# Splitting the early AdaLN weight loads between two borrowed tiles, and the matmul loop that consumes them

A Trainium2 kernel in Tile, reviewed for correctness before it was run.

## The reference

~~~python
import jax
import jax.numpy as jnp
from jax import lax
import numpy as np
D_MODEL = 1024
BATCH = 1
SEQ = 256
DEPTH = 2
GRID_W = 64
CTX_LEN = 256
CHUNK = 64
N_MIXERS = 2
RET_HEADS = 4
RET_QK = D_MODEL
RET_V = 2 * D_MODEL
RET_DK = RET_QK // RET_HEADS
RET_DV = RET_V // RET_HEADS
RET_IN = 2 * RET_QK + 2 * RET_V
GLA_HEADS = 4
GLA_K = D_MODEL // 2
GLA_V = D_MODEL
GLA_DK = GLA_K // GLA_HEADS
GLA_DV = GLA_V // GLA_HEADS
GLA_GATE_RANK = 16
GLA_TAU = 16.0
GLA_IN = 2 * GLA_K + 2 * GLA_V + 2 * GLA_GATE_RANK
D_FF = ((8 * D_MODEL // 3 + 255) // 256) * 256
N_EXPERTS = 8
TOP_K = 2
D_FF_EXPERT = 7 * D_MODEL // 2
ROPE_BASE = 10000.0
EPS = 1e-6
N_RET = (DEPTH + 1) // 2
N_GLA = DEPTH // 2
kernel_name = 'hybrid_retention_gla_moe_prefix_dit'
def rmsnorm(x, g):
    xf = x.astype(jnp.float32)
    y = xf * lax.rsqrt(jnp.mean(xf * xf, axis=-1, keepdims=True) + EPS)
    return (y * g.astype(jnp.float32)).astype(x.dtype)
def flip(t):
    return jnp.flip(t, axis=1)
def to_chunks(t):
    b, l, h, d = t.shape
    return t.reshape(b, l // CHUNK, CHUNK, h, d).transpose(1, 0, 3, 2, 4)
def from_chunks(t):
    n, b, h, c, d = t.shape
    return t.transpose(1, 0, 3, 2, 4).reshape(b, n * c, h, d)
def rope_1d(t, pos):
    half = t.shape[-1] // 2
    freqs = ROPE_BASE ** (-jnp.arange(half, dtype=jnp.float32) / half)
    ang = pos[:, None] * freqs[None, :]
    cos = jnp.cos(ang)[None, :, None, :].astype(t.dtype)
    sin = jnp.sin(ang)[None, :, None, :].astype(t.dtype)
    t1, t2 = t[..., :half], t[..., half:]
    return jnp.concatenate([t1 * cos - t2 * sin, t1 * sin + t2 * cos], axis=-1)
def rope_axial(t):
    length = t.shape[1]
    rows = length // GRID_W
    row = jnp.broadcast_to(jnp.arange(rows, dtype=jnp.float32)[:, None], (rows, GRID_W)).reshape(length)
    col = jnp.broadcast_to(jnp.arange(GRID_W, dtype=jnp.float32)[None, :], (rows, GRID_W)).reshape(length)
    half = t.shape[-1] // 2
    return jnp.concatenate([rope_1d(t[..., :half], row), rope_1d(t[..., half:], col)], axis=-1)
def retention_scan(q, k, v, log_gamma, state0):
    pos = jnp.arange(CHUNK, dtype=jnp.float32)
    lg = log_gamma.astype(jnp.float32)
    diff = pos[:, None] - pos[None, :]
    dmat = jnp.where(diff >= 0, jnp.exp(lg[:, None, None] * jnp.maximum(diff, 0.0)), 0.0)
    q_decay = jnp.exp(lg[:, None] * (pos + 1.0))[:, :, None]
    k_decay = jnp.exp(lg[:, None] * (CHUNK - 1.0 - pos))[:, :, None]
    chunk_decay = jnp.exp(lg * CHUNK)[:, None, None]
    def step(s, inp):
        qc, kc, vc = inp
        scores = jnp.einsum('bhid,bhjd->bhij', qc, kc) * dmat
        o = jnp.einsum('bhij,bhjv->bhiv', scores, vc) + jnp.einsum('bhid,bhdv->bhiv', qc * q_decay, s)
        s = s * chunk_decay + jnp.einsum('bhjd,bhjv->bhdv', kc * k_decay, vc)
        return s, o
    s, o = lax.scan(step, state0, (to_chunks(q), to_chunks(k), to_chunks(v)))
    return from_chunks(o), s
def retention_state(k, v, log_gamma):
    length = k.shape[1]
    t = jnp.arange(length, dtype=jnp.float32)
    w = jnp.exp(log_gamma.astype(jnp.float32)[None, :] * (length - 1.0 - t)[:, None])
    return jnp.einsum('blhd,blhv->bhdv', k * w[None, :, :, None], v).astype(jnp.float32)
def gla_scan(q, k, v, log_a, state0):
    causal = jnp.tril(jnp.ones((CHUNK, CHUNK), dtype=bool))[:, :, None]
    def step(s, inp):
        qc, kc, vc, gc = inp
        b = jnp.cumsum(gc, axis=2)
        rel = jnp.where(causal, b[:, :, :, None, :] - b[:, :, None, :, :], -jnp.inf)
        scores = jnp.einsum('bhjd,bhid,bhjid->bhji', qc, kc, jnp.exp(rel))
        o = jnp.einsum('bhji,bhiv->bhjv', scores, vc) + jnp.einsum('bhjd,bhdv->bhjv', qc * jnp.exp(b), s)
        b_last = b[:, :, -1:, :]
        s = s * jnp.exp(b_last)[:, :, 0, :, None] + jnp.einsum('bhid,bhiv->bhdv', kc * jnp.exp(b_last - b), vc)
        return s, o
    s, o = lax.scan(step, state0, (to_chunks(q), to_chunks(k), to_chunks(v), to_chunks(log_a)))
    return from_chunks(o), s
def gla_state(k, v, log_a):
    b = jnp.cumsum(log_a, axis=1)
    return jnp.einsum('blhd,blhv->bhdv', k * jnp.exp(b[:, -1:] - b), v).astype(jnp.float32)
def retention_mixer(h_ctx, h_lat, w_in, log_decay, gn_w, gn_b, w_out, with_ctx_out):
    batch = h_lat.shape[0]
    log_gamma = -jnp.exp(log_decay.astype(jnp.float32))
    qs = RET_QK + RET_V
    def query_side(p):
        b, l, _ = p.shape
        return p[..., :RET_QK].reshape(b, l, RET_HEADS, RET_DK), p[..., RET_QK:]
    def state_side(p):
        b, l, _ = p.shape
        k = p[..., :RET_QK].reshape(b, l, RET_HEADS, RET_DK) * (RET_DK ** -0.5)
        return k, p[..., RET_QK:].reshape(b, l, RET_HEADS, RET_DV)
    def finish(o, g):
        b, l = o.shape[:2]
        mu = jnp.mean(o, axis=-1, keepdims=True)
        var = jnp.mean(jnp.square(o - mu), axis=-1, keepdims=True)
        o = ((o - mu) * lax.rsqrt(var + EPS)).reshape(b, l, RET_V)
        o = (o * gn_w.astype(jnp.float32) + gn_b.astype(jnp.float32)).astype(g.dtype)
        return (o * jax.nn.silu(g)) @ w_out
    zeros = jnp.zeros((batch, RET_HEADS, RET_DK, RET_DV), jnp.float32)
    p_lat = h_lat @ w_in
    ql, gl = query_side(p_lat[..., :qs])
    kl, vl = state_side(p_lat[..., qs:])
    ql, kl = rope_axial(ql), rope_axial(kl)
    if with_ctx_out:
        p_ctx = h_ctx @ w_in
        qc, gc = query_side(p_ctx[..., :qs])
        kc, vc = state_side(p_ctx[..., qs:])
        oc_f, s_f = retention_scan(qc, kc, vc, log_gamma[0], zeros)
        oc_b, s_b = retention_scan(flip(qc), flip(kc), flip(vc), log_gamma[1], zeros)
        out_ctx = finish(oc_f + flip(oc_b), gc)
    else:
        kc, vc = state_side(h_ctx @ w_in[:, qs:])
        s_f = retention_state(kc, vc, log_gamma[0])
        s_b = retention_state(flip(kc), flip(vc), log_gamma[1])
        out_ctx = None
    ol_f, _ = retention_scan(ql, kl, vl, log_gamma[0], s_f)
    ol_b, _ = retention_scan(flip(ql), flip(kl), flip(vl), log_gamma[1], s_b)
    out_lat = finish(ol_f + flip(ol_b), gl)
    return out_lat, out_ctx
def gla_log_gate(a, w_up, b):
    z = (a @ w_up + b).astype(jnp.float32)
    return (jax.nn.log_sigmoid(z) / GLA_TAU).reshape(a.shape[0], a.shape[1], GLA_HEADS, GLA_DK)
def gla_mixer(h_ctx, h_lat, w_in, w_gate_up, b_gate, norm_g, w_out, with_ctx_out):
    batch = h_lat.shape[0]
    qs = GLA_K + GLA_V
    def query_side(p):
        b, l, _ = p.shape
        q = p[..., :GLA_K].reshape(b, l, GLA_HEADS, GLA_DK) * (GLA_DK ** -0.5)
        return q, p[..., GLA_K:]
    def state_side(p):
        b, l, _ = p.shape
        k = p[..., :GLA_K].reshape(b, l, GLA_HEADS, GLA_DK)
        v = p[..., GLA_K:GLA_K + GLA_V].reshape(b, l, GLA_HEADS, GLA_DV)
        a_f = p[..., GLA_K + GLA_V:GLA_K + GLA_V + GLA_GATE_RANK]
        a_b = p[..., GLA_K + GLA_V + GLA_GATE_RANK:]
        return k, v, gla_log_gate(a_f, w_gate_up[0], b_gate[0]), gla_log_gate(a_b, w_gate_up[1], b_gate[1])
    def finish(o, r):
        b, l = o.shape[:2]
        o = o * lax.rsqrt(jnp.mean(o * o, axis=-1, keepdims=True) + EPS)
        o = (o.reshape(b, l, GLA_V) * norm_g.astype(jnp.float32)).astype(r.dtype)
        return (o * jax.nn.silu(r)) @ w_out
    zeros = jnp.zeros((batch, GLA_HEADS, GLA_DK, GLA_DV), jnp.float32)
    p_lat = h_lat @ w_in
    ql, rl = query_side(p_lat[..., :qs])
    kl, vl, laf_l, lab_l = state_side(p_lat[..., qs:])
    if with_ctx_out:
        p_ctx = h_ctx @ w_in
        qc, rc = query_side(p_ctx[..., :qs])
        kc, vc, laf_c, lab_c = state_side(p_ctx[..., qs:])
        oc_f, s_f = gla_scan(qc, kc, vc, laf_c, zeros)
        oc_b, s_b = gla_scan(flip(qc), flip(kc), flip(vc), flip(lab_c), zeros)
        out_ctx = finish(oc_f + flip(oc_b), rc)
    else:
        kc, vc, laf_c, lab_c = state_side(h_ctx @ w_in[:, qs:])
        s_f = gla_state(kc, vc, laf_c)
        s_b = gla_state(flip(kc), flip(vc), flip(lab_c))
        out_ctx = None
    ol_f, _ = gla_scan(ql, kl, vl, laf_l, s_f)
    ol_b, _ = gla_scan(flip(ql), flip(kl), flip(vl), flip(lab_l), s_b)
    out_lat = finish(ol_f + flip(ol_b), rl)
    return out_lat, out_ctx
def swiglu(h, w_gate, w_up, w_down):
    return (jax.nn.silu(h @ w_gate) * (h @ w_up)) @ w_down
def moe_swiglu(h, w_router, w_gate, w_up, w_down):
    logits = (h @ w_router).astype(jnp.float32)
    top_vals, top_idx = lax.top_k(logits, TOP_K)
    top_w = jax.nn.softmax(top_vals, axis=-1)
    gates = jnp.sum(jax.nn.one_hot(top_idx, N_EXPERTS, dtype=jnp.float32) * top_w[..., None], axis=-2)
    out = jnp.zeros_like(h)
    for e in range(N_EXPERTS):
        out = out + gates[..., e:e + 1].astype(h.dtype) * swiglu(h, w_gate[e], w_up[e], w_down[e])
    return out
def setup_inputs(seed: int = 0) -> dict:
    key = jax.random.key(seed)
    keys = iter(jax.random.split(key, 32))
    f32 = jnp.float32
    d = D_MODEL
    def nrm(shape, scale):
        return jax.random.normal(next(keys), shape, f32) * scale
    base_decay = jnp.log(-jnp.log1p(-(2.0 ** (-5.0 - jnp.arange(RET_HEADS, dtype=f32)))))
    return {
        'x': nrm((BATCH, SEQ, d), 1.0),
        'c': nrm((BATCH, d), 1.0),
        'ctx': nrm((BATCH, CTX_LEN, d), 1.0),
        'c_ctx': nrm((d,), 1.0),
        'ada_w': nrm((DEPTH, d, 6 * d), 0.5 * d ** -0.5),
        'ada_b': nrm((DEPTH, 6 * d), 0.02),
        'norm_mix_g': 1.0 + nrm((DEPTH, d), 0.02),
        'norm_ffn_g': 1.0 + nrm((DEPTH, d), 0.02),
        'final_g': 1.0 + nrm((d,), 0.02),
        'ret_w_in': nrm((N_RET, d, RET_IN), d ** -0.5),
        'ret_log_decay': base_decay[None, None, :] + nrm((N_RET, 2, RET_HEADS), 0.1),
        'ret_gn_w': 1.0 + nrm((N_RET, RET_V), 0.02),
        'ret_gn_b': nrm((N_RET, RET_V), 0.02),
        'ret_w_out': nrm((N_RET, RET_V, d), RET_V ** -0.5),
        'gla_w_in': nrm((N_GLA, d, GLA_IN), d ** -0.5),
        'gla_w_gate_up': nrm((N_GLA, 2, GLA_GATE_RANK, GLA_K), GLA_GATE_RANK ** -0.5),
        'gla_b_gate': nrm((N_GLA, 2, GLA_K), 0.1),
        'gla_norm_g': 1.0 + nrm((N_GLA, GLA_V), 0.02),
        'gla_w_out': nrm((N_GLA, GLA_V, d), GLA_V ** -0.5),
        'ffn_w_gate': nrm((N_RET, d, D_FF), d ** -0.5),
        'ffn_w_up': nrm((N_RET, d, D_FF), d ** -0.5),
        'ffn_w_down': nrm((N_RET, D_FF, d), D_FF ** -0.5),
        'moe_w_router': nrm((N_GLA, d, N_EXPERTS), d ** -0.5),
        'moe_w_gate': nrm((N_GLA, N_EXPERTS, d, D_FF_EXPERT), d ** -0.5),
        'moe_w_up': nrm((N_GLA, N_EXPERTS, d, D_FF_EXPERT), d ** -0.5),
        'moe_w_down': nrm((N_GLA, N_EXPERTS, D_FF_EXPERT, d), D_FF_EXPERT ** -0.5),
    }
def reference(x, c, ctx, c_ctx, ada_w, ada_b, norm_mix_g, norm_ffn_g, final_g,
              ret_w_in, ret_log_decay, ret_gn_w, ret_gn_b, ret_w_out,
              gla_w_in, gla_w_gate_up, gla_b_gate, gla_norm_g, gla_w_out,
              ffn_w_gate, ffn_w_up, ffn_w_down,
              moe_w_router, moe_w_gate, moe_w_up, moe_w_down):
    lat, cx = x, ctx
    silu_c = jax.nn.silu(c)
    silu_cc = jax.nn.silu(c_ctx)
    for i in range(DEPTH):
        last = i == DEPTH - 1
        j = i // N_MIXERS
        mod_l = (silu_c @ ada_w[i] + ada_b[i])[:, None, :]
        mod_c = (silu_cc @ ada_w[i] + ada_b[i])[None, None, :]
        sh1_l, sc1_l, g1_l, sh2_l, sc2_l, g2_l = jnp.split(mod_l, 6, axis=-1)
        sh1_c, sc1_c, g1_c, sh2_c, sc2_c, g2_c = jnp.split(mod_c, 6, axis=-1)
        h_l = rmsnorm(lat, norm_mix_g[i]) * (1.0 + sc1_l) + sh1_l
        h_c = rmsnorm(cx, norm_mix_g[i]) * (1.0 + sc1_c) + sh1_c
        if i % N_MIXERS == 0:
            mix_l, mix_c = retention_mixer(h_c, h_l, ret_w_in[j], ret_log_decay[j], ret_gn_w[j],
                                           ret_gn_b[j], ret_w_out[j], not last)
        else:
            mix_l, mix_c = gla_mixer(h_c, h_l, gla_w_in[j], gla_w_gate_up[j], gla_b_gate[j],
                                     gla_norm_g[j], gla_w_out[j], not last)
        lat = lat + g1_l * mix_l.astype(lat.dtype)
        if not last:
            cx = cx + g1_c * mix_c.astype(cx.dtype)
        h_l = rmsnorm(lat, norm_ffn_g[i]) * (1.0 + sc2_l) + sh2_l
        if last:
            n_c = 0
            h_all = h_l
        else:
            n_c = cx.shape[1]
            h_c = rmsnorm(cx, norm_ffn_g[i]) * (1.0 + sc2_c) + sh2_c
            h_all = jnp.concatenate([h_c, h_l], axis=1)
        if i % 2 == 0:
            f = swiglu(h_all, ffn_w_gate[j], ffn_w_up[j], ffn_w_down[j])
        else:
            f = moe_swiglu(h_all, moe_w_router[j], moe_w_gate[j], moe_w_up[j], moe_w_down[j])
        lat = lat + g2_l * f[:, n_c:].astype(lat.dtype)
        if not last:
            cx = cx + g2_c * f[:, :n_c].astype(cx.dtype)
    return rmsnorm(lat, final_g)
_drawn_inputs = setup_inputs
def setup_inputs(seed=0):
    import zlib
    import numpy as np
    out = dict(_drawn_inputs(seed))
    spreads = {}
    factors = {'norm_mix_g': 3.826,
     'norm_ffn_g': 4.301,
     'final_g': 3.003,
     'ret_gn_w': 8.0,
     'ret_gn_b': 8.0,
     'gla_b_gate': 5.438,
     'gla_norm_g': 8.0}
    for name, (base, spread) in spreads.items():
        noise = np.random.default_rng([zlib.crc32(name.encode()), seed]).standard_normal(out[name].shape)
        drawn = base * np.exp(spread * noise) if base else spread * noise
        out[name] = jnp.asarray(drawn.astype(out[name].dtype))
    for name, factor in factors.items():
        out[name] = (out[name] * factor).astype(out[name].dtype)
    return out
~~~

## The kernel before

This version passed the check below.

Parts that the change does not touch are left out, as marked.

~~~python
from contextlib import ExitStack
from itertools import chain, cycle
import concourse.bass as bass
import concourse.tile as tile
from concourse import mybir
from concourse._compat import with_exitstack
F32 = mybir.dt.float32
F32R = mybir.dt.float32r
AF = mybir.ActivationFunctionType
OP = mybir.AluOpType
P = 128
D = 1024
KT = D // P
NTOK = 512
DFF = 2816
EPS = 1e-6
HALVES = (slice(0, 512), slice(512, 1024))
BLOCKS = (slice(0, 512), slice(512, 768), slice(768, 1024))
BUFS = {"raw": 4, "wlo": 3, "whi": 3}
STREAMS = ((0, slice(256, 512)), (1, slice(0, 256)))
@with_exitstack
def tile_hybrid(ctx: ExitStack, tc: tile.TileContext, a, out):
    nc = tc.nc
    cp = ctx.enter_context(tc.tile_pool(name="cp", bufs=1))
    wp = ctx.enter_context(tc.tile_pool(name="wp", bufs=3))
    state = {"pieces": 2}
    def gap(pool, nbytes):
        pool.tile([P, nbytes // 4], F32, name=f"gap{state.setdefault('gaps', 0)}", bufs=1)
# ... lines 29 to 34 left out
    def slot(kind, dt=F32R):
        where = next(state["plan"][kind]) if "plan" in state else "a"
        if where == "b":
            return state["more"].tile([P, 2048], dt, tag="more", name=kind + "2", bufs=3)
        if where == "a":
            return wp.tile([P, 2048], dt, tag=kind, name=kind, bufs=BUFS[kind])
        return where()
    def wraw(src, cuts=None):
        k = src.shape[1]
        v = slot("raw", F32)[:, :k * src.shape[2]].rearrange("p (k n) -> p k n", k=k)
        with held(state.get("queue", ())):
            for ns in cuts or (slice(0, src.shape[2]),):
                i = nc.sync.dma_start(v[:, :, ns], src[:, :, ns])
        if "queue" in state:
            state["queue"] = [i.ins]
        return v
    def wsplit(src, lo_engine=nc.vector, cuts=None):
        if state.get("ready"):
            return state["ready"].pop(0)
        raw = wraw(src, cuts)
        k, n = src.shape[1:]
        hi, lo = (slot(kind)[:, :k * n].rearrange("p (k n) -> p k n", k=k) for kind in ("whi", "wlo"))
        with held():
            step = k // state["pieces"]
            for ns in cuts or (slice(0, n),):
                for ks in (slice(i, i + step) for i in range(0, k, step)):
                    state["split"] = nc.scalar.copy(hi[:, ks, ns], raw[:, ks, ns])
                    state["lost"] = lo_engine.tensor_tensor(lo[:, ks, ns], raw[:, ks, ns], hi[:, ks, ns].bitcast(F32), OP.subtract)
        return hi, lo
    def rows(w, r0, nr, c0, ncol):
        return w[r0:r0 + nr, c0:c0 + ncol].rearrange("(k p) n -> p k n", p=P)
    def mm3(ps, lh, ll, rh, rl, first, last):
        nc.tensor.matmul(ps, lh, rh, start=first, stop=False)
# ... lines 68 to 70 left out
    tp = ctx.enter_context(tc.tile_pool(name="tp", bufs=3))
    pro = ExitStack()
    pr = pro.enter_context(tc.tile_pool(name="pr", bufs=1, reuse_waits="tile"))
    tokens = [pr.tile([P, 2, D], F32, name=n) for n in ("tok_ctx", "tok_lat")]
    base = cp.tile([P, 257], F32, name="base")
    junk = pr.tile([P, D], F32, name="junk")
    small = pr.tile([P, 256], F32, name="small")
    vec, adab = small[:, 0:128], small[0:96, 128:256]
    nc.vector.memset(vec, 0.0)
    nc.sync.dma_start(vec[0:8, :], a["c"].rearrange("o (r p) -> (o r) p", p=P))
    nc.scalar.dma_start(vec[8:16, :], a["c_ctx"].rearrange("(r p) -> r p", p=P))
    nc.sync.dma_start(base, a["k_base"])
    nc.sync.dma_start(tokens[0], a["ctx"][0].rearrange("(t p) n -> p t n", p=P))
    nc.sync.dma_start(tokens[1], a["x"][0].rearrange("(t p) n -> p t n", p=P))
    nc.scalar.dma_start(adab, a["ada_b"].rearrange("l (r p) -> (l r) p", p=P))
    nc.scalar.dma_start(vec[16:32, :], a["norm_mix_g"].rearrange("l (r p) -> (l r) p", p=P))
    nc.gpsimd.dma_start(vec[32:48, :], a["norm_ffn_g"].rearrange("l (r p) -> (l r) p", p=P))
    nc.gpsimd.dma_start(vec[48:64, :], a["ret_gn_w"].rearrange("l (r p) -> (l r) p", p=P))
    nc.gpsimd.dma_start(vec[64:80, :], a["ret_gn_b"].rearrange("l (r p) -> (l r) p", p=P))
    nc.gpsimd.dma_start(vec[80:88, :], a["gla_norm_g"].rearrange("l (r p) -> (l r) p", p=P))
    ld = cp.tile([P, 2, 4], F32, name="ld")
    nc.scalar.dma_start(ld, a["ret_log_decay"][0].unsqueeze(0).to_broadcast([P, 2, 4]))
    ident = base[:, 0:128]
    fold = base[:, 128:256]
    one = cp.tile([P, 1], F32, name="one")
    nc.vector.memset(one, 1.0)
    ones = one.to_broadcast([P, P])
    inv = cp.tile([P, 1], F32, name="inv")
    nc.vector.memset(inv, 1.0 / D)
    epsc = cp.tile([P, 1], F32, name="epsc")
    nc.vector.memset(epsc, EPS)
    spare1 = cp.tile([P, 1], F32, name="spare1")
    act = ExitStack()
    ap = act.enter_context(tc.tile_pool(name="ap", bufs=1, side="right", reuse_waits="tile"))
    xs = [ap.tile([P, KT, 256], F32, tag=f"x{i}", name=f"x{i}") for i in range(2)]
    hh = ap.tile([P, KT, NTOK], F32R, name="hh")
    hl = ap.tile([P, KT, NTOK], F32R, tag="hl", name="hl")
    gap(ap, 384)
    vecT = cp.tile([P, 128], F32, name="vecT")
    wrt = cp.tile([P, KT, 8], F32, name="wrt")
    adabT = cp.tile([P, 96], F32, name="adabT")
    cT = cp.tile([P, 2 * KT + 30], F32, name="cT")
    nc.vector.memset(cT, 0.0)
    mods = [cp.tile([P, 48, 2], F32, name=f"mod{i}") for i in range(2)]
    def new_ps(name="ps", bufs=None, tag="ps"):
        return state["pp"].tile([P, 512], F32, tag=tag, name=name, bufs=bufs or state["banks"])
    def gain(layer, which, base_col, A=None, ks=slice(0, KT), streams=2):
        A = A or cp.tile([P, KT, 2], F32, name=f"A{layer}{which}")
        n = ks.stop - ks.start
        g = vecT[:, base_col + ks.start:base_col + ks.stop].unsqueeze(2).to_broadcast([P, n, streams])
        sc = mods[layer][:, which * 24 + 8 + ks.start:which * 24 + 8 + ks.stop, :streams]
        nc.vector.scalar_tensor_tensor(A[:, ks, :streams], sc, 1.0, g, OP.add, OP.mult)
        return A
    def ada_load(layer, c0, n, halves=None):
        if not halves:
            return [wraw(rows(a["ada_w"][layer], 0, D, c0, n))]
        res = [t.rearrange("p (k n) -> p k n", k=KT) for t in halves]
        for i, t in enumerate(res):
            nc.sync.dma_start(t, rows(a["ada_w"][layer], 0, D, c0 + i * n // 2, n // 2))
        return res
    def ada_cols(layer, c0, n, raws=None):
        ps = new_ps("psada")
        raws = raws or ada_load(layer, c0, n)
        w = n // len(raws)
        for i, raw in enumerate(raws):
            for k in range(KT):
                g = 32 * (k % 4)
                i1 = nc.tensor.matmul(ps[g:g + 32, i * w:i * w + w], cT[:, 2 * k:2 * k + 32], raw[:, k, :], start=k < 4, stop=k >= 4)
        state["mm"] = i1.ins
        ada_end(layer, c0, n, ps)
    def ada_end(layer, c0, n, ps):
        part = tp.tile([P, NTOK], F32, tag="sq", bufs=2, name="part")[:, :n]
        nc.vector.transpose(part, ps[:, :n])
        k = n // 32
        rows2 = tp.tile([P, 16, 2], F32, tag="rows2", name="rows2", bufs=2)[:, :k, :]
        nc.vector.tensor_copy(rows2, part.rearrange("p (j r) -> p j r", r=32)[:, :, 0:2])
        state["ada"] = state.get("ada", []) + [lambda: ada_fold(layer, c0, rows2)]
    def ada_fold(layer, c0, rows2, streams=2):
        k = rows2.shape[1]
        ps = new_ps("psada2")[:, :2 * k].rearrange("p (j s) -> p j s", s=2)[:, :, :streams]
        state["mm"] = nc.tensor.matmul(ps, fold, rows2[:, :, :streams], start=True, stop=True).ins
        r, k4 = c0 // 128, k // 4
        own = ps.rearrange("p (m q) s -> p m q s", q=4)
        for q in range(4):
            qs = slice(32 * q, 32 * q + 32)
            b = adabT[qs, layer * 48 + r:layer * 48 + r + k4].unsqueeze(2).to_broadcast([32, k4, streams])
            nc.vector.tensor_tensor(mods[layer][qs, r:r + k4, :streams], own[qs, :, q, :], b, OP.add)
    def ada_flush():
        for fold in state.pop("ada", ()):
            fold()
    def ada_units(units, part, rest, behind=()):
        def load(layer, c0, streams):
            return wraw(rows(a["ada_w"][layer], 0, D, c0, 256))
        raw = load(*units[0])
        fold = None
        yield 5
        for n, (layer, c0, streams) in enumerate(units):
            sums = [tp.tile([P, 256], F32, tag="acc", name="sum", bufs=2) for _ in range(streams)]
            for k in range(KT):
                for s, t in enumerate(sums):
                    w = cT[:, 2 * k + s:2 * k + s + 1]
                    if k == 0:
                        with held(behind if n == 0 else ()):
                            nc.vector.tensor_scalar(t, raw[:, k, :], w, None, OP.mult)
                    else:
                        nc.vector.scalar_tensor_tensor(t, raw[:, k, :], w, t, OP.mult, OP.add)
                if k == KT // 2 - 1:
                    yield part * streams
                    if fold:
                        ada_fold(*fold)
                        state["left"] -= 1
                        fold = None
            if n < len(units) - 1:
                raw = load(*units[n + 1])
            yield part * streams
            if n % 2 == 0:
                rows2 = tp.tile([P, 16, 2], F32, tag="rows2", name="rows2", bufs=2)
            for s, t in enumerate(sums):
                b = tp.tile([P, 256], F32, tag="half", name="turned")
# ... lines 190 to 192 left out
            if n % 2:
                fold = (layer, c0 - 256, rows2, streams)
            yield rest * streams
        ada_fold(*fold)
        state["left"] = 0
        yield 0
    def ada_plan(chunks, *pace):
        units = [(layer, c * 512 + i, 1 if layer and c > 3 else 2) for layer, c in chunks for i in (0, 256)]
        state["left"] = len(chunks)
        state["steps"] = ada_units(units, *pace)
        state["due"] = next(state["steps"])
# ... lines 204 to 214 left out
    class Norm:
        def __init__(self, layer, which, A, stream):
            self.layer, self.which, self.A, (self.s, self.sl) = layer, which, A, stream
            self.late = None
        def square(self, kt, lag=False):
            if kt == 0:
                self.acc = tp.tile([P, 256], F32, tag="acc", name="acc", bufs=2)
            sq = self.acc if kt == 0 else tp.tile([P, 256], F32, tag="half", name="sq")
# ... lines 223 to 242 left out
        def root(self, mean, scale):
            w = tp.tile([P, 8], F32, tag="rs", name="rs", bufs=2)
# ... lines 245 to 252 left out
            dg = tp.tile([P, 256], F32, tag="half", name="dg")
# ... lines 254 to 257 left out
        def spread(self):
            ps = new_ps("psr")[:, 0:256]
            nc.tensor.matmul(ps, ones, self.dg, start=True, stop=True)
            self.r = tp.tile([P, 256], F32, tag="rstd", name="rstd", bufs=2)
            nc.scalar.copy(self.r, ps)
        def apply(self, *kts):
            s, sl = self.s, self.sl
            A = self.A() if callable(self.A) else self.A
            for kt in kts:
                tmp = tp.tile([P, 256], F32, tag="half", name="tmp")
                B = mods[self.layer][:, self.which * 24 + kt, s:s + 1]
# ... lines 269 to 277 left out
    class Boundary:
        def __init__(self, layer, which, base_col, order):
            A = []
            def get():
                if not A:
                    A.append(gain(layer, which, base_col))
                return A[0]
            self.order = order
            self.first, self.second = (Norm(layer, which, get, st) for st in order)
        def before(self, part, mt):
            if part == 0:
# ... lines 289 to 299 left out
        def after(self, n):
# ... lines 301 to 305 left out
            elif n == 2:
                self.second.apply(4, 5, 6, 7)
    def add_gated(mt, ps, layer, which, streams, off=0):
        for s, sl in streams:
            g = mods[layer][:, which * 24 + 16 + mt, s:s + 1]
            i = nc.vector.scalar_tensor_tensor(xs[s][:, mt, :], ps[:, sl.start - off:sl.stop - off], g, xs[s][:, mt, :],
                                               OP.mult, OP.add)
            state["added"] = i.ins
    with ExitStack() as ph:
        p0 = ExitStack()
        state["pp"] = p0.enter_context(tc.tile_pool(name="pp", bufs=8, space=bass.MemoryType.PSUM))
# ... lines 317 to 319 left out
        for s in range(2):
            nc.scalar.activation(cT[:, s:2 * KT:2], ps[:, 8 * s:8 * s + 8], AF.Silu)
        norms = []
        for st, t in zip(STREAMS[::-1], tokens):
            ss = tp.tile([P, 2], F32, tag="ss", name="ss", bufs=2)
# ... lines 325 to 342 left out
        A = cp.tile([P, KT, 2], F32, name="A00")
# ... lines 344 to 357 left out
        edge = Boundary(0, 1, 32, STREAMS[::-1])
        retention(tc, nc, a, locals(), new_ps, wsplit, wraw, rows, mm3, add_gated)
        edge2 = Boundary(1, 0, 24, STREAMS)
        ffn(tc, nc, a, locals(), new_ps, wsplit, rows, mm3, add_gated)
        tail = gla(tc, nc, a, locals(), new_ps, wsplit, rows, mm3, add_gated)
        moe(tc, nc, a, out, locals(), new_ps, wsplit, rows, mm3)
        act.close()
def run(steps):
# ... lines 366 to 377 left out
def retention(tc, nc, a, env, new_ps, wsplit, wraw, rows, mm3, add_gated):
# ... lines 379 to 381 left out
    with ExitStack() as ph:
        rp = ph.enter_context(tc.tile_pool(name="rp", bufs=1, reuse_waits="tile"))
        rope = rp.tile([P, 160], F32, name="rope")[:, 0:136].rearrange("p (a n) -> p a n", a=2)
        ld = env["ld"]
        def mask(h):
            tab = wraw(a["k_ret"])
            dm = rp.tile([P, 384], F32, tag="dm", name="dm")
            cm = rp.tile([P, 384], F32, tag="cm", name="cm")
            e = [tp.tile([P, NTOK], F32, tag="sq", bufs=2, name=f"e{i}")[:, :384] for i in range(2)]
# ... lines 391 to 396 left out
            e = [tp.tile([P, NTOK], F32, tag="sq", bufs=2, name=f"x{i}")[:, :384] for i in range(2)]
            nc.scalar.activation(e[0], tab[:, 0, :], AF.Exp, scale=f, bias=lg256[:, 0, h:h + 1])
            nb = rp.tile([P, 1], F32, tag="nb", name="nb")
# ... lines 400 to 408 left out
        def pair(shape, tag):
            return [rp.tile([P] + shape, F32R, tag=tag + n, name=tag + n) for n in "hl"]
        def qk_proj(h):
            res = []
            for which, c0 in (("q", h * 256), ("k", 3072 + h * 256)):
                wh, wl = wsplit(rows(w_in, 0, D, c0, 256))
                th, tl = pair([2, NTOK], which)
                for dt in range(2):
# ... lines 417 to 422 left out
                    t = tp.tile([P, NTOK], F32, tag="sq", bufs=2, name="t")
# ... lines 424 to 432 left out
                    split(t, *(x[:, dt, 256:512].rearrange("p (r c) -> p r c", r=4) for x in (th, tl)))
                res.append((th, tl))
            return res
        def scores(q, k, dm, cm):
            pc, pl = pair([2, NTOK], "pc"), pair([2, 256], "pl")
            for jt in range(2):
                js = slice(jt * 128, jt * 128 + 128)
                m0 = 128 - 128 * jt
                for own, dst, ks, qs in ((cm, pc, js, slice(0, 512)),
# ... lines 442 to 445 left out
                    t = tp.tile([P, NTOK], F32, tag="sq", bufs=2, name="t")[:, 0:qs.stop - qs.start]
# ... lines 447 to 451 left out
        def v_steps(h, v, n=2):
            pss = [new_ps() for _ in range(4)]
            step = KT // n
            for kt in range(KT):
                k = kt % step
                if k == 0:
                    wh, wl = wsplit(rows(w_in, kt * 128, step * 128, 4096 + h * 512, 512))
                for tt in range(4):
                    ts = slice(tt * 128, tt * 128 + 128)
# ... lines 461 to 472 left out
        def pv(pc, pl, v):
            o = [rp.tile([P, 4, 256], F32, tag="o", name="o", bufs=2) for _ in range(2)]
            for tt in range(4):
                ps = new_ps()
                src = [[t[:, jt, tt * 128:tt * 128 + 128] for t in pc] + [jt] for jt in range(2)]
                if tt >= 2:
                    src += [[t[:, jt, (tt - 2) * 128:(tt - 1) * 128] for t in pl] + [2 + jt] for jt in range(2)]
                for n, (ph, plo, j) in enumerate(src):
                    mm3(ps, ph, plo, v[0][:, j, :], v[1][:, j, :], n == 0, n == len(src) - 1)
                st = rp.tile([P, 6], F32, tag="st", name="st", bufs=2)
                mv = rp.tile([P, 2], F32, tag="mv", name="mv", bufs=2)
# ... lines 484 to 486 left out
                w = rp.tile([P, 4], F32, tag="w4", name="w4", bufs=2)
# ... lines 488 to 498 left out
        def g_proj(h, g=None, hfs=(0, 1)):
            g = g or [rp.tile([P, NTOK], F32, tag="g", name="g", bufs=4) for _ in range(4)]
            for hf in hfs:
                wh, wl = wsplit(rows(w_in, 0, D, 1024 + h * 512 + hf * 256, 256))
                for m in range(2):
                    ps = new_ps()
# ... lines 505 to 512 left out
        def gated(h, o, g, fts=range(4), res=None):
            oh, ol = res or ([], [])
            for ft in fts:
                ps = new_ps()
# ... lines 517 to 519 left out
                u = tp.tile([P, NTOK], F32, tag="sq", bufs=2, name="u")
# ... lines 521 to 523 left out
                oh.append(rp.tile([P, NTOK], F32R, tag="g", name="oh", bufs=4))
                if ft % 2 == 0:
                    lo = rp.tile([P, 4, 256], F32R, tag="o", name="ol", bufs=2)
# ... lines 527 to 530 left out
        def out_proj(h, oh, ol):
            ws = [wsplit(rows(w_out, h * 512, 512, nh * 512, 512)) for nh in range(2)]
            parts = [STREAMS] if h < 3 else [STREAMS[1:], STREAMS[:1]]
            for n, part in enumerate(parts):
                cols = slice(min(sl.start for _, sl in part), max(sl.stop for _, sl in part))
                pss = []
                def halves(mts, fts):
                    for mt in mts:
                        if 0 in fts:
# ... lines 540 to 545 left out
                ahead = range(4) if h == 3 and n == 0 else ()
                halves(ahead, (0, 1))
                for mt in range(KT):
                    halves((mt,), (2, 3) if mt in ahead else range(4))
                    ps = pss[mt]
                    env["ada_beat"](2.56)
# ... lines 552 to 556 left out
        def early(tags):
            if tags[0] == tags[1]:
                return [rp.tile([P, 4, 256], F32, tag=t, name="early", bufs=2).rearrange("p a n -> p (a n)") for t in tags]
            return [rp.tile([P, 2, NTOK], F32, tag=t, name="early").rearrange("p a n -> p (a n)") for t in tags]
        state = env["state"]
        places = [('o', 'o'), ('qh', 'ql'), ('kh', 'kl'), ('pch', 'pcl')]
        quarters, units, loaded = iter(range(4)), iter([c0 for q in range(1, 4) for c0 in (256 * q, 1024 + 256 * q)]), []
        for what in "LLmAvAmLLAAvmvLLvAAvmvvv":
            with env["held"]([state["mm"]]):
                if what == "m":
                    env["modulate"](next(quarters))
                elif what == "L":
                    c0 = next(units)
                    loaded.append((c0, env["ada_load"](0, c0, 256, early(places.pop(0)) if places else None)))
                elif what == "A":
                    c0, raws = loaded.pop(0)
                    env["ada_cols"](0, c0, 256, raws)
                else:
                    next(steps)
        for _ in steps:
            pass
        nc.sync.dma_start(rope, a["k_rope"])
        env["gap"](rp, 416)
        lg = rp.tile([P, 2, 4], F32, name="lg")
        nc.scalar.activation(lg, ld, AF.Exp)
        nc.vector.tensor_scalar(lg, lg, -1.0, None, OP.mult)
        lg256 = rp.tile([P, 2, 4], F32, name="lg256")
# ... lines 584 to 608 left out
def ffn(tc, nc, a, env, new_ps, wsplit, rows, mm3, add_gated):
    hh, hl, tp = (env[k] for k in ("hh", "hl", "tp"))
    wg, wu, wd = (a["ffn_w_" + n][0] for n in ("gate", "up", "down"))
    with ExitStack() as ph:
        fp = ph.enter_context(tc.tile_pool(name="fp", bufs=2, reuse_waits="tile"))
        env["gap"](fp, 128)
        nc.sync.dma_start(env["wrt"], a["moe_w_router"][0].rearrange("(k p) e -> p k e", p=P))
        def up(c):
            ws = [wsplit(rows(w, 0, D, c * 256, 256)) for w in (wg, wu)]
            ah = fp.tile([P, 2, NTOK], F32R, tag="ah", name="ah")
            al = fp.tile([P, 2, NTOK], F32R, tag="al", name="al")
            banks = [[new_ps(), new_ps()] for _ in range(2)]
            for part, cols in enumerate([slice(0, 256), slice(256, 512)] if c == 0 else [slice(0, 512)]):
                ts = [tp.tile([P, NTOK], F32, tag="sq", bufs=2, name="t")[:, cols] for _ in range(2)]
                for n, (wh, wl) in enumerate(ws):
                    for m in range(2):
                        ms = slice(m * 128, m * 128 + 128)
# ... lines 626 to 641 left out
        def down(cs, acts):
            ws = [wsplit(rows(wd, c * 256, 256, 0, D)) for c in cs]
            last = len(cs) > 1
            for n, part in enumerate([[st] for st in env["edge2"].order] if last else [STREAMS]):
                cols = slice(min(sl.start for _, sl in part), max(sl.stop for _, sl in part))
                for mt in range(KT):
                    ps = new_ps()
                    ms = slice(mt * 128, mt * 128 + 128)
                    k = 2 * len(cs)
                    for ft in range(k):
                        wh, wl = ws[ft // 2]
# ... lines 653 to 673 left out
def gla(tc, nc, a, env, new_ps, wsplit, rows, mm3, add_gated):
# ... lines 675 to 677 left out
    H = 4
    with ExitStack() as ph:
        gp = ph.enter_context(tc.tile_pool(name="gp", bufs=1, reuse_waits="tile"))
        masks = gp.tile([P, 7, 128], mybir.dt.uint8, name="masks")
        q, kl, kc = (gp.tile([P, H, 256], F32, name=n) for n in ("q", "kl", "kc"))
        L = gp.tile([P, 2, H, 514], F32, name="L")
# ... lines 684 to 687 left out
        one = gp.tile([P, 256], F32, name="one")
        nc.gpsimd.memset(one, 1.0)
        rr = env["ap"].tile([P, KT, 256], F32, tag="x1", name="rr")
        slot = env["slot"]("raw", F32)
        lvl = slot[:, :896]
        nc.gpsimd.dma_start(lvl, a["k_lvl"])
# ... lines 694 to 717 left out
        def k_proj(ws, dst, cols, after=None):
            for p, (wh, wl) in enumerate(ws):
                ps = new_ps()
                for m in range(2):
# ... lines 722 to 729 left out
        def q_proj(p):
            wh, wl = wsplit(rows(w_in, 0, D, p * 256, 256))
            ps = new_ps()
            for m in range(2):
# ... lines 734 to 750 left out
        def cumulate_context():
            for d, t in enumerate((sf, pb)):
                for h in range(H):
                    scan(L[:, d, h, d:d + 256], not d)
                expmul(t, t, kc)
                yield
        def scores(p, res):
            hs = slice(2 * p, 2 * p + 2)
            qp, kp, bp, cp_ = q[:, hs, :], kl[:, hs, :], b[:, hs, :], c[:, hs, :]
            pd = gc.tile([P, 2, 2, 128], F32, tag="pd", name="pd")
            po = gc.tile([P, 2, 2, 128], F32, tag="po", name="po")
            pc = gc.tile([P, 2, 2, 256], F32, tag="pc", name="pc")
# ... lines 763 to 769 left out
            for lv, s in enumerate((128, 64, 32, 16, 8, 4, 2, 1)):
                dq = gc.tile([P, 2, 256], F32, tag="dq", name="dq", bufs=2)
                dk = gc.tile([P, 2, 256], F32, tag="dk", name="dk", bufs=2)
                def blk(t):
                    return t.rearrange("p h (n u s) -> p h n u s", u=2, s=s)
                B, C, Q, K = blk(bp), blk(cp_), blk(dq), blk(dk)
# ... lines 776 to 803 left out
            for h in range(2):
# ... lines 805 to 810 left out
                nc.scalar.copy(pc[:, h, :, :].rearrange("p j t -> p (j t)"), ps)
            res.extend((pd, po, pc))
        def v_proj(p, res):
            if p == 0:
                v0.append(gp.tile([P, 4, 512], F32, tag="v", name="v0"))
            v = v0[0]
            res.append(v)
            pss = [new_ps() for _ in range(4)]
            for hf in range(2):
                wh, wl = wsplit(rows(w_in, hf * 512, 512, 2048 + p * 512, 512))
                for k in range(4):
                    kt = hf * 4 + k
# ... lines 823 to 826 left out
            for tt in range(4):
                nc.scalar.copy(v[:, tt, :], pss[tt])
        def r_proj(p, res):
            r = rr[:, 4 * p:4 * p + 4, :]
            res.append(r)
            for hf in range(2):
                wh, wl = wsplit(rows(w_in, 0, D, 512 + p * 512 + hf * 256, 256))
                ps = new_ps()
                for m in range(2):
# ... lines 836 to 841 left out
        def pv(p, pd, po, pc, v):
            os = [t[:, 2 * p:2 * p + 2, :] for t in (q, kl)]
            ss = gc.tile([P, 4], F32, tag="ss", name="ss", bufs=2)
            for it in range(2):
                ps = new_ps()
                ts = slice(it * 128, it * 128 + 128)
                for h in range(2):
                    src = [(pc[:, h, jt, ts], jt) for jt in range(2)]
                    src += [((pd if jt == it else po)[:, h, jt, :], 2 + jt) for jt in range(2)]
                    for n, (l, j) in enumerate(src):
                        nc.tensor.matmul(ps[:, h * 256:h * 256 + 256], l, v[:, j, h * 256:h * 256 + 256],
                                         start=n == 0, stop=n == 3)
                for h in range(2):
                    nc.scalar.copy(os[it][:, h, :], ps[:, h * 256:h * 256 + 256])
                    sq = tp.tile([P, 256], F32, tag="half", name="sq")
# ... lines 857 to 859 left out
        def normed(os, ss):
            t = gc.tile([P, 4], F32, tag="t4", name="t")
            r = gc.tile([P, 4], F32, tag="r4", name="r")
            u = gc.tile([P, 4], F32, tag="u4", name="u")
# ... lines 864 to 874 left out
        def gated(p, o, r):
# ... lines 876 to 878 left out
            for h in range(2):
                ps = new_ps()
                u = tp.tile([P, NTOK], F32, tag="sq", bufs=2, name="u")
# ... lines 882 to 893 left out
        def out_weights(p):
            return [wsplit(rows(w_out, p * 512, 512, nh * 512, 512)) for nh in range(2)]
        def out_proj(ws, oh, ol, then=None):
            if then:
                then(-1)
            for mt in range(KT):
# ... lines 900 to 907 left out
                yield
        wk = [wsplit(rows(w_in, 0, D, 1536 + p * 256, 256)) for p in range(2)]
        run(k_proj(wk, kl, lat, env["edge2"].after))
        wa = env["wraw"](rows(w_in, 0, D, 3072, 32))
        wh = gp.tile([P, 2048], F32R, tag="v", name="wa")
        wh, wl = (wh[:, i:i + 768].rearrange("p (k c n) -> p k c n", k=KT, c=3) for i in (0, 768))
# ... lines 914 to 917 left out
        wuh = gp.tile([98, 2, 512], F32R, name="wuh")
        aT = gp.tile([98, NTOK], F32R, name="aT")
# ... lines 920 to 942 left out
        gc = ph.enter_context(tc.tile_pool(name="gc", bufs=1, reuse_waits="tile"))
# ... lines 944 to 962 left out
        spare = env["ap"].tile([P, 2, 2048], F32, tag="hl", name="spare")
# ... lines 964 to 967 left out
def moe(tc, nc, a, out, env, new_ps, wsplit, rows, mm3):
# ... lines 969 to 971 left out
    E, FE, FC = 8, 3584, 512
    NC = FE // FC
# ... lines 974 to 977 left out
    with ExitStack() as ph:
        mp = ph.enter_context(tc.tile_pool(name="mp", bufs=1, reuse_waits="tile"))
        xp = ph.enter_context(tc.tile_pool(name="xp", bufs=2))
        env["state"]["more"] = mp
        A11 = mp.tile([P, KT, 2], F32, name="A11")
        lg = mp.tile([P, 2, E], F32, name="lg")
        th, tl = (mp.tile([P, 2, D], F32R, name=n) for n in ("th", "tl"))
        km = mp.tile([P, 320], F32, name="km")
        xl = mp.tile([P, 2, D], F32, name="xl")
        g2b = mp.tile([P, D], F32, name="g2b")
# ... lines 988 to 991 left out
        up01, one01 = (mp.tile([P, P], F32R, name=n) for n in ("up01", "one01"))
        nc.gpsimd.tensor_copy(up01, upper)
        nc.gpsimd.tensor_copy(one01, one)
        A = env["gain"](1, 1, 40, A11, streams=1)
        aw = mp.tile([P, KT * E + 24], F32, name="aw")
# ... lines 997 to 999 left out
        w3 = mp.tile([P, 4, 2], F32, name="w3")
# ... lines 1001 to 1008 left out
        def spread_row(col, dst):
            ps = new_ps()
            for k in range(4):
                state["spread"] = nc.tensor.matmul(ps[:, k * 128:k * 128 + 128], col(k).to_broadcast([P, P]), ident,
                                                   start=True, stop=True).ins
            nc.scalar.copy(dst, ps if len(dst.shape) == 2 else ps.rearrange("p (a n) -> p a n", a=dst.shape[1]))
        us = [new_ps()]
        def route(half):
# ... lines 1017 to 1021 left out
        def logits():
            t = tp.tile([P, 256], F32, tag="half", name="parts")
# ... lines 1024 to 1029 left out
        def means():
            pss = [new_ps()[:, 0:1] for _ in range(2)]
            def add(t, first):
                for i, ps in enumerate(pss):
                    k = nc.tensor.matmul(ps, t[:, i * 128:i * 128 + 128], env["inv"], start=first, stop=not first)
                return k.ins
# ... lines 1036 to 1045 left out
        def keep_tokens(q):
            for tt, ps in enumerate(turned[2 * q:2 * q + 2]):
                with env["held"](() if q else [state["added"], squared[-2]]):
                    i = (nc.scalar.copy if q or tt else nc.vector.tensor_copy)(xl[:, tt, q * 512:q * 512 + 512], ps)
            return i.ins
        cb = mp.tile([P, E], F32, name="cb")
        def then(mt):
            if mt < 0:
                spare = state["spare"]
                xr = ap.tile([P, 2048], F32, tag="x1", name="xr")
                start = [{"s": lambda: next(spare), "x": lambda: xr}.get(w, w) for w in "assaabbabx"]
                state["plan"] = {"raw": chain(4 * start, cycle(w for w in "assaabbabx" if w in "ab")),
                                 "wlo": cycle("a"), "whi": cycle("a")}
                ps = new_ps()
# ... lines 1060 to 1062 left out
                nc.scalar.copy(cb, ps[:, 0:E])
                ready.append(wsplit(rows(sel(wg, 0), 0, 512, 0, FC)))
            else:
                norm.square(mt)
                squared.append(norm.squared)
            if mt == 5:
                route(0)
                turn_tokens(0)
                ready.append(wsplit(rows(sel(wg, 0), 512, 512, 0, FC), nc.gpsimd))
        ready, squared = [], []
        env["tail"](then)
# ... lines 1074 to 1087 left out
        with env["held"]([i]):
            i = route(1)
        for tt, c in enumerate(mean):
            nc.vector.tensor_scalar(w3[:, 0, tt:tt + 1], c, EPS, None, OP.add)
        r = rstd()
# ... lines 1093 to 1112 left out
        gt = mp.tile([P, 2, E, E], F32, name="gt")
        eq = mp.tile([P, 2, E, E], F32, name="eq")
        selm = mp.tile([P, 2, E], F32R, name="selm")
        left = mp.tile([P, 2, E], F32, name="left")
        gate = mp.tile([P, 2, E], F32, name="gate")
        mx = mp.tile([P, 2], F32, name="mx")
# ... lines 1119 to 1139 left out
        pos = mp.tile([P, 2, E], F32, name="pos")
# ... lines 1141 to 1147 left out
        cmax = mp.tile([1, 1], F32, name="cmax")
        cint = mp.tile([1, 1], mybir.dt.int32, name="cint")
# ... lines 1150 to 1167 left out
        env["state"]["pp"] = ph.enter_context(tc.tile_pool(name="pm", bufs=8, space=bass.MemoryType.PSUM, reuse_waits="tile"))
# ... lines 1169 to 1171 left out
        GG = ap.tile([P, KT, 256], F32R, tag="x0", name="GG")
        def gather(p_col, g_col, n):
            w = n * 128
            odd = state["pair"] = 1 - state.get("pair", 0)
            if not odd and len(xs) < 2:
                xs.append(ap.tile([P, KT, NTOK], F32R, tag="hl", name="xb"))
            G = GG[:, 4 * odd:4 * odd + 2, 0:w].rearrange("p t (e s) -> p t e s", e=n)
            GT = GG[:, 4 * odd + 2:4 * odd + 2 + n, :].rearrange("p e (t s) -> p e t s", t=2)
            gs = xp.tile([P, n], F32, tag="gs", name="gs")
# ... lines 1181 to 1200 left out
            def piece(kt):
                ps = new_ps()[:, 0:w]
                ks = slice(kt * 128, kt * 128 + 128)
                for n, (src, tt) in enumerate(((th, 0), (th, 1), (tl, 0), (tl, 1))):
                    nc.tensor.matmul(ps, src[:, tt, ks], G[:, tt].rearrange("p e s -> p (e s)"), start=n == 0, stop=n == 3)
                t = tp.tile([P, 256], F32, tag="half", name="t")[:, 0:w]
# ... lines 1207 to 1219 left out
        def up(e, c, xh, xw, mid=()):
            pss = [new_ps(), new_ps()]
            t = tp.tile([P, NTOK], F32, tag="sq", bufs=2, name="t")
# ... lines 1223 to 1225 left out
            for w, ps in zip((wg, wu), pss):
                for hf in range(2):
                    wh, wl = wsplit(rows(sel(w, e), hf * 512, 512, c * FC, FC))
                    if w is wu and hf == 1:
                        silu()
# ... lines 1231 to 1239 left out
        def turn(t):
# ... lines 1241 to 1243 left out
            ah = xp.tile([P, 4, P], F32R, tag="ah", name="ah")
            al = xp.tile([P, 4, P], F32R, tag="al", name="al")
# ... lines 1246 to 1249 left out
        def down(e, c, ah, al, y, last=False, mid=None, between=None):
            for hf in range(2):
                cuts = BLOCKS if last and hf else None
                wh, wl = wsplit(rows(sel(wd, e), c * FC + hf * 256, 256, 0, D), cuts=cuts)
                if mid and hf == (0 if between else 1):
                    mid()
# ... lines 1256 to 1261 left out
        def gated(y, gs, cs):
            n = cs.stop - cs.start
            t = tp.tile([P, NTOK], F32, tag="sq", bufs=2, name="t")[:, 0:n]
# ... lines 1265 to 1293 left out
        def gathered(e):
            pieces, res = gather(lambda tt, i: pos[:, tt, e + i:e + i + 1], lambda tt, i: gate[:, tt, e + i:e + i + 1], 2)
            for i in range(2):
                ex[e + i] = res[i]
            return pieces
        pieces = gathered(0)
# ... lines 1300 to 1312 left out
        for n, (e, c) in enumerate(items):
            state["pieces"] = 2 if n < 2 or n >= len(items) - 2 else 1
            if e and e % 2 == 0 and c == 0:
                while todo:
# ... lines 1317 to 1325 left out
            else:
# ... lines 1327 to 1337 left out
                if (pe, pc) == (0, NC - 1):
                    yy = ap.tile([P, KT, 256], F32R, tag="x1", name="yy")
# ... lines 1340 to 1342 left out
        fg = [tp.tile([P, 256], F32, tag=tag, name="fg", bufs=2) for tag in ("acc", "rstd") for _ in range(2)]
        for i, t in enumerate(fg):
            nc.scalar.dma_start(t, a["final_g"][i * 256:i * 256 + 256].unsqueeze(0).to_broadcast([P, 256]))
        ss = mp.tile([P, 3, 2], F32, name="ss")
# ... lines 1347 to 1391 left out
        with tc.If(many > 128):
            nc.vector.tensor_scalar(pos, pos, -128.0, None, OP.add)
            with tc.For_i(0, E, 1) as e:
# ... lines 1395 to 1406 left out
                for t in (pos, gate):
                    r = mp.tile([P, 2, E], F32, tag="rot", name="rot")
# ... lines 1409 to 1417 left out
_INS = ['x', 'c', 'ctx', 'c_ctx', 'ada_w', 'ada_b', 'norm_mix_g', 'norm_ffn_g', 'final_g',
# ... lines 1419 to 1422 left out
def constants():
# ... lines 1424 to 1429 left out
    base[:, 128:256] = np.tile(np.eye(32), (4, 4))
# ... lines 1431 to 1453 left out
def kernel(**inputs):
# ... lines 1455 to 1459 left out
    for name, v in {**{n: inputs[n] for n in _INS}, **constants()}.items():
        v = np.ascontiguousarray(v)
        arrays[f"in_{name}_dram"] = v
        args[name] = nc.dram_tensor(f"in_{name}_dram", v.shape, mybir.dt.from_np(v.dtype), kind="ExternalInput").ap()
    o = nc.dram_tensor("out_0_dram", (1, 256, 1024), F32, kind="ExternalOutput").ap()
# ... lines 1465 to 1469 left out
~~~

## The change

Some AdaLN weight blocks of 1024 rows by 256 columns are loaded early into pairs of tiles that the retention phase will need only later. The change splits such a block by rows, four k-tiles of full width per tile, where it was split by columns before. Each DMA run in DRAM grows from 512 B to 1 KiB. The projection becomes a single pass of eight matmuls of 256 columns, where two passes of eight matmuls of 128 columns were issued.

~~~diff
--- before.py
+++ after.py
@@ -123,20 +123,19 @@
         return A
     def ada_load(layer, c0, n, halves=None):
         if not halves:
             return [wraw(rows(a["ada_w"][layer], 0, D, c0, n))]
-        res = [t.rearrange("p (k n) -> p k n", k=KT) for t in halves]
+        res = [t.rearrange("p (k n) -> p k n", k=KT // 2) for t in halves]
         for i, t in enumerate(res):
-            nc.sync.dma_start(t, rows(a["ada_w"][layer], 0, D, c0 + i * n // 2, n // 2))
+            nc.sync.dma_start(t, rows(a["ada_w"][layer], i * D // 2, D // 2, c0, n))
         return res
     def ada_cols(layer, c0, n, raws=None):
         ps = new_ps("psada")
         raws = raws or ada_load(layer, c0, n)
-        w = n // len(raws)
-        for i, raw in enumerate(raws):
-            for k in range(KT):
-                g = 32 * (k % 4)
-                i1 = nc.tensor.matmul(ps[g:g + 32, i * w:i * w + w], cT[:, 2 * k:2 * k + 32], raw[:, k, :], start=k < 4, stop=k >= 4)
+        for k in range(KT):
+            g = 32 * (k % 4)
+            raw = raws[k * len(raws) // KT][:, k % (KT // len(raws)), :]
+            i1 = nc.tensor.matmul(ps[g:g + 32, :n], cT[:, 2 * k:2 * k + 32], raw, start=k < 4, stop=k >= 4)
         state["mm"] = i1.ins
         ada_end(layer, c0, n, ps)
     def ada_end(layer, c0, n, ps):
         part = tp.tile([P, NTOK], F32, tag="sq", bufs=2, name="part")[:, :n]
~~~

## The check

The check is the build for the chip, then a run in the instruction-level simulator with its race detector on. The run must end, and the outputs must be finite and agree with the reference within bounds. The ways it can end:

A. it passes
B. a data race: two accesses to the same memory (SBUF, PSUM or DRAM) that nothing orders, a PSUM bank conflict among them
C. a semaphore race: a wait that different increments can meet, or an increment or clear that is not ordered with a wait and can change what the wait sees
D. deadlock or hang: instructions wait on each other for ever, whether the build finds the cycle, the simulator stops, or the run times out
E. NaN or inf turns up in an output or on the way
F. wrong values: finite, but they differ from the reference by more than the check allows
G. a read of memory that was never written or still holds another tile's data, or an access out of bounds
H. the build refuses the kernel: no space, an operand or instruction that the hardware rules do not allow, or a check of the builder such as low-precision accumulation
I. the chip stops the program with an error

## The review, before the run

**Load shapes.** `early` hands over two flat `[P, 1024]` views: `[P, 4, 256]` for tag `o`, `[P, 2, 512]` for `qh/ql`, `kh/kl` and `pch/pcl`.
- `t.rearrange("p (k n) -> p k n", k=KT // 2)` gives `[P, 4, 256]`.
- The source `rows(a["ada_w"][layer], i * D // 2, D // 2, c0, n)` takes rows 0–511 for i=0 and 512–1023 for i=1, with columns `c0:c0+256`. `rows` turns this into `[128, 4, 256]`.
- The shapes match, every byte of both tiles is written, and the argument order agrees with `rows(w, r0, nr, c0, ncol)`.

**Index arithmetic in `ada_cols`.**
- Two raws: `k * 2 // 8` is 0 for k=0..3 and 1 for k=4..7. `k % (8 // 2)` is 0,1,2,3,0,1,2,3. Global k-tile k is therefore tile k//4, row block k%4, which is what the DMA stored.
- One raw: the index is `k // 8 = 0` and the block is `k % 8 = k`, as in the old loop.
- The stationary slice `cT[:, 2 * k:2 * k + 32]` still uses the global k, so weights and conditioning stay paired.

**PSUM.**
- One bank is written, `ps[g:g + 32, :n]` with n=256, or 1 KiB of 2 KiB.
- k=0..3 open quadrants 0..3 with `start`. k=4..7 accumulate on the same quadrants and columns and then stop.
- The Trainium skill's "PSUM — Partial Sum Buffer" says a first matmul clears the bits of its bank for the quadrants it writes. The four groups therefore do not disturb each other.
- The old two-raw form cleared each quadrant again for the second column half. That second clear is now gone.
- All 256 columns that `ada_end` transposes from `ps[:, :n]` are written.
- This matmul pattern already ran in the passing version. The loop string has six `L` and `places` has four entries, so the last two loads went through `wraw` as one raw of `[P, 8, 256]`.

**Ordering.**
- Each half is written by one `nc.sync.dma_start` and read by four matmuls. Tile derives the DMA-to-matmul wait and the release from these accesses.
- `early` still allocates the same tiles in the same order, and their first writes keep that order, so slot rotation of `o` (bufs=2) and the single-buffer tags is unchanged.
- The first half is free after four matmuls. Later writers of `qh`, `o` and the rest still wait for the last reader.
- `state["mm"]` is the k=7 matmul, as before the last issued, so the `held([state["mm"]])` edges keep their meaning. They point backwards and add no cycle.

**Numerics.** Each output column in quadrant g/32 sums k-tile q and then q+4 in fp32, the same order as before. `fold` combines the quadrants later, untouched. Results should be identical, so routing decisions in the MoE cannot flip.

**DMA.** Runs are now 256 fp32, or 1 KiB, and the partition dimension stays at 128. The access pattern is the one `wraw` uses, with four k blocks where that has eight.

**Least trust.** The place to doubt is a caller in omitted lines, around the first modulation block. If one passed `ada_cols` two column-split raws, for example two `[P, 8, 256]` loads with n=512, the new indexing would read `[P, 256]` against 512 output columns and the build would refuse it. The visible callers do not do this. The first quarter fits `ada_load(0, c0, 256)` with one raw, and any caller that passes `halves` of the size the old code required (4n elements each) still works. A second, smaller doubt is that fewer PE instructions shift Tile's schedule and expose a latent slot cycle. No first-write order in the code changed.

Chances: A 94, B 1, C 0.5, D 1, E 0.5, F 1, G 0.5, H 1.5, I 0.

Forecast: A

## The result

The version passed the check. It also gave the right result on a Trainium2 chip.

## Which parts matter

Each of these was run through the same check:

- the change without its part at lines 127 to 129 (from `res = [t.rearrange("p (k n) -> p k n", k=KT) for t in halves]`) of the kernel before: was refused by the build ("AssertionError: matmul output free dimension mismatch: expected 128 (rhs free dimension), but got 256 /   line 1465, in kernel: tile_hybrid(tc, args, o) /   line 358, in tile_hybrid: retention(tc, nc, a, locals(), new_ps, wsplit, wraw, rows, mm3, add_gated)")
- the change without its part at lines 134 to 138 (from `w = n // len(raws)`) of the kernel before: was refused by the build ("AssertionError: matmul output free dimension mismatch: expected 256 (rhs free dimension), but got 128 /   line 1466, in kernel: tile_hybrid(tc, args, o) /   line 359, in tile_hybrid: retention(tc, nc, a, locals(), new_ps, wsplit, wraw, rows, mm3, add_gated)")

## Why

**The two halves of the change have to agree, and they do.** `ada_load` now views each borrowed tile as `[P, 4, 256]` and fills it with `rows(a["ada_w"][layer], i * D // 2, D // 2, c0, n)`. For i=0 that is rows 0 to 511, and for i=1 rows 512 to 1023. In `ada_cols`, `raws[k * len(raws) // KT]` picks tile 0 for k=0 to 3 and tile 1 for k=4 to 7, and `k % (KT // len(raws))` picks block 0 to 3 inside it. So k-tile k of the weights meets `cT[:, 2 * k:2 * k + 32]`, whose index stays global.

**The runs with a part left out show that neither half stands alone.**
- With the old load and the new loop, the build refused a matmul: "expected 128 (rhs free dimension), but got 256". The tiles were still `[P, 8, 128]` while the output was `ps[g:g + 32, :n]` with n=256.
- With the new load and the old loop it refused the reverse: "expected 256 (rhs free dimension), but got 128". There `w = n // len(raws)` was still 128 while each block was 256 columns wide.

Both slips change a width, so the builder's shape test finds them.

**A slip that keeps the widths would not be caught that way.** Writing `raws[k % len(raws)]`, or indexing `cT` by the block inside the tile, gives legal shapes and pairs weight rows with the wrong part of the conditioning vector. By the code that means finite, wrong values. Not run.

**Both forms of input are exercised.** The string `"LLmAvAmLLAAvmvLLvAAvmvvv"` has six `L` and `places` has four entries. Four blocks come as two row halves. The last two come through `wraw` as one tile, for which the index reduces to `raws[0][:, k, :]`, as before.

**Accumulation.** k=0 to 3 start in quadrants 0 to 3, and k=4 to 7 add to the same quadrants and columns of one bank. The Trainium skill, "PSUM — Partial Sum Buffer", states that a first matmul clears the written-bits of its whole bank, but only in the quadrants it writes, so the four open groups do not disturb each other. A quadrant now opens once per block. In the old two-tile form it opened twice, the second time after the first column half was complete. Every output element still sums k-tile q and then q+4.

**Ordering.** Each half tile has one DMA writer and four matmul readers, and Tile draws the waits from those accesses. `early` is untouched, so tiles are allocated and first written in the same order. `state["mm"] = i1.ins` is still the last matmul of the block's projection, and `ada_fold`, which also sets `state["mm"]`, is untouched. So `env["held"]([state["mm"]])` is handed the matmul at the same point in the program as before.

**Not settled.** No timing is shown, so whether longer DMA runs and fewer matmuls save time is open. Bitwise equality with the old version is reasoned from the summation order and was not measured. The schedule Tile chose is not shown either.

## On a chip

The version gave the right result on a Trainium2 chip, so for correctness the simulator pass leaves little open here. No timing from simulator or chip is shown. The Trainium skill's "DMA: Bandwidth & Descriptors" puts the line-rate threshold at 512 B, which the old 512 B runs already met, so a gain from 1 KiB runs would have to be measured.

## The review in hindsight

The forecast of a pass was right. The deciding step was the index arithmetic: "Global k-tile k is therefore tile k//4, row block k%4, which is what the DMA stored." It was worked for two raws and for one, and counting six `L` against four `places` showed that both forms occur.

The place named as least trustworthy was a hidden caller passing column-split raws, with the remark that "the build would refuse it". The run with only the loop changed met a mismatch of that kind, 128 columns against 256, and was refused for it. The pass of the whole version shows that no caller traced in this build passes two column-split tiles.

The review could have separated the slips that the builder catches from those it cannot. The width mismatch is loud. A wrong tile choice at equal width would pass the builder's shape test, and the review's check of k//4 against the DMA's row order is what closed that one.

## What to carry to other kernels

When a change alters how an operand is split between tiles, write out for every loop index which source rows each tile slot holds and which the consumer reads, for each form of input the function accepts. Both one-sided versions of this change were refused for a width mismatch, so the builder guards widths. A pairing error between equal shapes passes that test and has to be closed by hand or by a comparison of values. If the split also changes the matmul groups in a PSUM bank, recount which quadrants each first matmul clears.
